# A change to a kernel

A Trainium2 kernel in raw Bass. Each change is traced through the code before it is run; then its result is given, and at the end why.

## The inputs

From the reference program:

~~~python
D_MODEL = 1024
BATCH = 1
SEQ = 512
DEPTH = 1
GDN_HEADS = 4
GDN_HEAD_DIM = 128
GDN_WIDTH = GDN_HEADS * GDN_HEAD_DIM
CONV_WIDTH = 4
GDN_CHUNK = 64
DSA_HEADS = 4
DSA_HEAD_DIM = 128
DSA_WIDTH = DSA_HEADS * DSA_HEAD_DIM
Q_RANK = 256
KV_RANK = 256
IDX_HEADS = 16
IDX_DIM = 64
IDX_TOPK_MAX = 256
Q_BLOCK = 128
REL_BUCKETS = 32
REL_MAX_DIST = 1024
PEER_HEADS = 8
PEER_KEYS = 128
PEER_EXPERTS = PEER_KEYS * PEER_KEYS
PEER_KEY_DIM = 256
PEER_TOPK = 16
PEER_BLOCK = 128
MIX_WIDTH = GDN_WIDTH + DSA_WIDTH
IN_SPLIT_SIZES = (GDN_WIDTH, GDN_WIDTH, GDN_WIDTH, GDN_WIDTH, GDN_HEADS, GDN_HEADS,
                  Q_RANK, KV_RANK, IDX_DIM, IDX_HEADS)
IN_WIDTH = sum(IN_SPLIT_SIZES)
EPS = 1e-6
F32 = jnp.float32
kernel_name = "hybrid_gdn_dsa_peer_block"
_drawn_inputs = setup_inputs
def setup_inputs(seed: int = 0) -> dict:
    key = jax.random.key(seed)
    ks = jax.random.split(key, 24)
    nrm = lambda k, shape, s: jax.random.normal(k, shape, F32) * s
    gain = lambda k, shape: 1.0 + 0.02 * jax.random.normal(k, shape, F32)
    dt = jnp.exp(jax.random.uniform(ks[4], (DEPTH, GDN_HEADS), F32, math.log(1e-3), math.log(1e-1)))
    return {
        "x": nrm(ks[0], (BATCH, SEQ, D_MODEL), 1.0),
        "ln1_g": gain(ks[1], (DEPTH, D_MODEL)),
        "w_in": nrm(ks[2], (DEPTH, D_MODEL, IN_WIDTH), D_MODEL ** -0.5),
        "conv_w": nrm(ks[3], (DEPTH, CONV_WIDTH, 3 * GDN_WIDTH), CONV_WIDTH ** -0.5),
        "a_log": jnp.log(jax.random.uniform(ks[5], (DEPTH, GDN_HEADS), F32, 1.0, 16.0)),
        "dt_bias": dt + jnp.log(-jnp.expm1(-dt)),
        "gdn_norm_g": gain(ks[6], (DEPTH, GDN_HEAD_DIM)),
        "q_norm_g": gain(ks[7], (DEPTH, Q_RANK)),
        "kv_norm_g": gain(ks[8], (DEPTH, KV_RANK)),
        "w_q_up": nrm(ks[9], (DEPTH, Q_RANK, DSA_WIDTH), Q_RANK ** -0.5),
        "w_qidx_up": nrm(ks[10], (DEPTH, Q_RANK, IDX_HEADS * IDX_DIM), Q_RANK ** -0.5),
        "w_kv_up": nrm(ks[11], (DEPTH, KV_RANK, 2 * DSA_WIDTH), KV_RANK ** -0.5),
        "idx_ln_g": gain(ks[12], (DEPTH, IDX_DIM)),
        "idx_ln_b": nrm(ks[13], (DEPTH, IDX_DIM), 0.02),
        "w_out": nrm(ks[14], (DEPTH, MIX_WIDTH, D_MODEL), MIX_WIDTH ** -0.5),
        "ln2_g": gain(ks[15], (DEPTH, D_MODEL)),
        "peer_w_query": nrm(ks[16], (DEPTH, D_MODEL, PEER_HEADS * PEER_KEY_DIM), D_MODEL ** -0.5),
        "peer_sub_keys_1": nrm(ks[17], (DEPTH, PEER_HEADS, PEER_KEYS, PEER_KEY_DIM // 2), (PEER_KEY_DIM // 2) ** -0.5),
        "peer_sub_keys_2": nrm(ks[18], (DEPTH, PEER_HEADS, PEER_KEYS, PEER_KEY_DIM // 2), (PEER_KEY_DIM // 2) ** -0.5),
        "peer_u": nrm(ks[19], (DEPTH, PEER_EXPERTS, D_MODEL), D_MODEL ** -0.5),
        "peer_v": nrm(ks[20], (DEPTH, PEER_EXPERTS, D_MODEL), PEER_HEADS ** -0.5),
        "rel_bias": nrm(ks[21], (REL_BUCKETS, DSA_HEADS), 0.5),
        "final_g": gain(ks[22], (D_MODEL,)),
    }
def setup_inputs(seed=0):
    import zlib
    import numpy as np
    out = dict(_drawn_inputs(seed))
    spreads = {}
    factors = {'gdn_norm_g': 21.178,
     'q_norm_g': 3.041,
     'kv_norm_g': 5.239,
     'idx_ln_g': 3.426,
     'idx_ln_b': 3.719,
     'final_g': 7.969,
     'ln2_g': 7.972}
    for name, (base, spread) in spreads.items():
        noise = np.random.default_rng([zlib.crc32(name.encode()), seed]).standard_normal(out[name].shape)
        drawn = base * np.exp(spread * noise) if base else spread * noise
        out[name] = __import__('jax').numpy.asarray(drawn.astype(out[name].dtype))
    for name, factor in factors.items():
        out[name] = (out[name] * factor).astype(out[name].dtype)
    return out
~~~

## The kernel

This version passes the check below. Parts that the changes do not touch are left out, as marked.

~~~python
from contextlib import ExitStack
import math
import numpy as np
import concourse.bass as bass
from concourse import mybir
F32 = mybir.dt.float32
F32R = mybir.dt.float32r
U32 = mybir.dt.uint32
BF16 = mybir.dt.bfloat16
ACT = mybir.ActivationFunctionType
ALU = mybir.AluOpType
AX = mybir.AxisListType
P = 128
T = 512
NB = T // P
D = 1024
DC = D // P
# ... lines 18 to 23 left out
TOPK = 128
BUCKETS = 32
PH, PK, PTOP = 8, 128, 16
CH = 32
# ... lines 28 to 33 stand in the diff
Z0, CQ0, CKV0, KI0, AB0 = 12, 16, 18, 20, 21
NPROJ = 22
NEG = -1e30
TAKEN = -3.0e38
# ... lines 38 to 41 left out
V_LN1, V_LN2, V_FIN, V_CONV, V_GDN, V_QN, V_KVN, V_IG, V_IB, V_EPS, V_ALOG, V_DTB, V_QK, V_ROWS, V_N = (
# ... lines 43 to 80 left out
class Tables:
# ... lines 82 to 84 left out
        self.bank = [outer.enter_context(nc.psum_tensor(f"bank{i}", [P, T], F32)) for i in range(6)]
        self.pair = outer.enter_context(nc.psum_tensor("bank67", [P, 2 * T], F32))
# ... lines 87 to 89 left out
    def sem(self, name):
        self.held.append(self.nc.alloc_semaphore(name=name))
        return self.held[-1]
# ... lines 93 to 109 left out
def project_stage(t, tag, w_d, n, source, gain, hi, lo, dest, add=None, side=None, y=None, fetch=None, then=None):
    nc = t.nc
    loaded = [t.sem(f"{tag}_loaded{s}") for s in range(2)]
    w_high, w_low, summed, stored, high, low, low_odd = (
        t.sem(f"{tag}_{k}") for k in ("w_high", "w_low", "summed", "stored", "high", "low", "low_odd"))
    side = side(stored) if side else {}
    if fetch:
        arrived, tables_in = [t.sem(f"{tag}_arrived{c}") for c in range(DC // 2)], t.sem(f"{tag}_tables_in")
        norm_cols = slice(0, (C_ONES + 1) * P)
    plain = ((0, 1, n // 2), lambda u, s, k: None)
    if gain is not None:
        squared, added, rooted, inverted, normed = (
            t.sem(f"{tag}_{k}") for k in ("squared", "added", "rooted", "inverted", "normed"))
    with ExitStack() as ctx:
        raw = ctx.enter_context(nc.sbuf_tensor(f"{tag}_raw", [P, 2, D], F32))
# ... lines 125 to 132 left out
        with nc.Block() as block:
            @block.sync
            def _(sp):
                def load(u, k):
                    for s in range(2):
                        if k:
                            sp.wait_ge(w_low, 2 * u + s - 1)
                        sp.dma_start(raw[:, s, :], w_d[2 * u + s]).then_inc(loaded[s], 16)
# ... lines 141 to 154 left out
            def _(act):
                a = nc.scalar.activation
                cuts, other = side.get("scalar", plain)
                def w_split(u, s, first):
# ... lines 159 to 161 left out
                    a(whi[:, s, :], raw[:, s, :], ACT.Copy).then_inc(w_high, 1)
                def store(u, s):
                    if add is None:
                        act.wait_ge(summed, 2 * u + s + 1)
                        a(dest(2 * u + s), t.bank[s][:], ACT.Copy).then_inc(stored, 1)
                def pair(u, k):
# ... lines 168 to 172 left out
                    if k == 0:
# ... lines 174 to 181 left out
                        for c in range(DC):
                            if gain is not None:
                                act.wait_ge(normed, c + 1)
                            a(hi[:, c, :], y[:, c, :], ACT.Copy).then_inc(high, 1)
# ... lines 186 to 258 left out
def convolution(t, proj, conv, sq, root):
    nc = t.nc
    taps, silu, squared, sumsq, rooted, inverted, normed = (
        t.sem("conv_" + k) for k in ("taps", "silu", "squared", "sumsq", "rooted", "inverted", "normed"))
# ... lines 263 to 317 left out
def mixer_stage(t, proj, conv, mix, wqi, a_in):
    nc = t.nc
    s = {n: t.sem("gdn_" + n) for n in (
# ... lines 321 to 325 left out
    s.update({n: t.sem("dsa_" + n) for n in (
# ... lines 327 to 340 left out
    with ExitStack() as ctx:
        def sb(name, shape):
            return ctx.enter_context(nc.sbuf_tensor("gdn_" + name, shape, F32))
# ... lines 344 to 389 left out
        with nc.Block() as block:
            @block.sync
            def _(sp):
# ... lines 393 to 402 left out
                sp.wait_ge(s["dots"], 3 * IH)
                for h in range(H):
                    sp.dma_start(slid[:, h, :], bass.AP(a_in["strip"].tensor, h * W, [[1, P], [1, T]])).then_inc(s["slid"], 16)
# ... lines 406 to 418 left out
            def _(dve):
# ... lines 420 to 557 left out
                for n in range(NCH):
# ... lines 559 to 566 left out
                    for part in range(2):
                        if part:
                            dve.wait_ge(s["ds"], n + 1)
# ... lines 570 to 609 left out
            def _(act):
                a = nc.scalar.activation
                def take_up(n):
# ... lines 613 to 618 left out
                    a(dest, bank[:], ACT.Copy).then_inc(s["up_out"], 1)
                def rectify(q):
                    S = (of_block(q)[0] + 1) * P
                    act.wait_ge(s["dots"], q + 1)
# ... lines 623 to 649 left out
                def turn(h):
                    act.wait_ge(s["a_t"], h + 1)
                    a(at[:, h, :], t.bank[5][:], ACT.Copy).then_inc(s["at"], 1)
# ... lines 653 to 667 left out
                for level in range(1, LEVELS):
                    for h in range(H):
                        act.wait_ge(s["x"], H * (level - 1) + h + 1)
                        a(x_w[:, h, :], t.bank[h % 2][:], ACT.Copy).then_inc(s["xs"], 1)
# ... lines 672 to 674 left out
                for h in range(H):
                    act.wait_ge(s["uw_t"], h + 1)
                    a(x_w[:, h, :], t.bank[4 + h % 2][:], ACT.Copy).then_inc(s["w"], 1)
                for q in range(IH, IH + 4):
                    rectify(q)
                for n in range(NCH):
# ... lines 681 to 683 left out
                    else:
                        h = n - 4
                        act.wait_ge(s["flip"], h + 1)
                        a(bias[:, h, :], t.bank[7][:], ACT.Copy).then_inc(s["bias"], 1)
                    act.wait_ge(s["out"], n + 1)
                    a(qk[:, 0:H, n * CHUNK:(n + 1) * CHUNK],
                      t.bank[5][:, 0:H * CHUNK].rearrange("p (h c) -> p h c", h=H), ACT.Copy).then_inc(s["o_copy"], 1)
# ... lines 691 to 706 left out
                def exps(u):
# ... lines 708 to 711 left out
                    a(pr[:, u % 4, 0:S], lg[:, u % 4, 0:S], ACT.Exp, bias=peak[:, u % 4:u % 4 + 1],
                      accum_out=total[:, u % 4:u % 4 + 1]).then_inc(s["exp"], 1)
                def store(u):
                    b, h = units[u]
                    act.wait_ge(s["pv"], u + 1)
                    a(mix[:, H + h, b * P:(b + 1) * P], t.bank[6 + u % 2][:, 0:P], ACT.Copy).then_inc(s["mixed"], 1)
                exps(0)
                exps(1)
                for u, (b, h) in enumerate(units):
# ... lines 721 to 724 left out
                    a(prt[:, u % 4, 0:S], t.bank[4 + u % 2][:, 0:S], ACT.Copy).then_inc(s["turned"], 1)
# ... lines 726 to 731 left out
            def _(pe):
# ... lines 733 to 801 left out
                def index_dots(q):
# ... lines 803 to 817 left out
                    mm(bank[:, 0:S], up_idx[i // 2][rows, b * P:(b + 1) * P], keys_i[rows, 0:S],
                       start=True, stop=True).then_inc(s["dots"], 1)
# ... lines 820 to 886 left out
                for n in range(NCH):
# ... lines 888 to 900 left out
                    last.then_inc(s["ds"], 1)
# ... lines 902 to 954 left out
                for u, (b, h) in enumerate(units):
# ... lines 956 to 962 left out
                    last.then_inc(s["prob_t"], 1)
                    if u:
                        if u == 1:
# ... lines 966 to 989 stand in the diff
        act_s = sb("act", [P, 4, TD])
        u_hi, u_lo = sb("u_hi", [P, 2, D], F32R), sb("u_lo", [P, 2, D], F32R)
        size = 2 * PH * P
        keys, qb = (early[:, k * size:(k + 1) * size].rearrange("p (a b) -> p a b", b=P) for k in range(2))
        SLOTS = PH * PTOP
        halves = early[:, 2 * size:4 * size].bitcast(BF16)
        mask = halves[:, 0:SLOTS * PTOP].rearrange("p (n a) -> p n a", a=PTOP)
        prod = halves[:, SLOTS * PTOP:3 * SLOTS * PTOP].rearrange("p (s n a) -> p s n a", s=2, a=PTOP)
        val = sb("val", [P, 2, PH, PTOP])
        num = sb("num", [P, 2, PH, PTOP], U32)
        pos, top = sb("pos", [P, PH, PTOP], U32), sb("top", [P, PH, PTOP])
        soft = sb("soft", [P, PH, PTOP])
        work = sb("work", [P, 2, PK])
        cand, cwork = sb("cand", [P, PH, CANDS]), sb("cwork", [P, CANDS])
        num_f = sb("num_f", [P, 2, PH, PTOP])
        step1, second = sb("step1", [P, PH, 2, PTOP // 2], BF16), sb("second", [P, PH, PTOP], BF16)
        pos_two, col_two = sb("pos_two", [P, SLOTS, 2], BF16), sb("col_two", [P, SLOTS, 2], BF16)
# ... lines 1007 to 1015 stand in the diff
        piece = sb("piece", [P, 3, TD, 2], BF16)
        iota = sb("iota", [P, P], BF16)
# ... lines 1018 to 1024 stand in the diff
                for j in range(BODY):
                    step(0, i, j, i == 0)
            for j in range(BODY):
                step(1, 0, j, True)
            with eng.Fori(1, BODIES[1]) as i:
                for j in range(BODY):
                    step(1, i, j, False)
            for j in range(BODY):
                step(2, 0, j, True)
        def number(phase, i, j):
            return START[phase] + BODY * i + j
        def turn(phase, i, j):
            return START[phase] // 4 + BODY // 4 * i + j // 4
        def tokens(i):
            return slice(OWN * P, (OWN + 1) * P) if i == 0 else slice((i - 1) * P, i * P)
        def low_wait(eng, phase, i, j):
            if phase == 0:
                eng.wait_ge(u_low, number(phase, i, j) + 1)
            else:
                eng.wait_ge(u_low_late, number(phase, i, j) + 1 - START[1])
        with nc.Block() as block:
            @block.sync
            def _(sp):
                def load(e, par):
                    sp.dma_start(raw[:, par, :], u_d[e]).then_inc(ld_u[par], 16)
                def store(e, par):
                    sp.wait_ge(active, e + 1)
                    sp.dma_start(active_d[e], act_s[:, par, :]).then_inc(kept_a[par], 16)
                def four(i, late, base):
                    for par in range(4):
                        e = 4 * i + par
                        sp.wait_ge(u_low_late if late else u_low, e - 3 - base)
# ... lines 1057 to 1063 left out
                with sp.Fori(2, START[1] // 4 + 1) as i:
                    four(i, False, 0)
                with sp.Fori(START[1] // 4 + 1, N // 4) as i:
# ... lines 1067 to 1069 left out
                sp.dma_start(ahead["gate"][:, 0], gates_d[:, :, 0:8, :]).then_inc(ahead["g"][0], 16)
                for e in range(4):
                    sp.wait_ge(kept_a[e], 16)
                    sp.dma_start(ahead["act"][:, e, :], active_d[e]).then_inc(ahead["w"][e], 16)
                for e in range(4):
                    sp.wait_ge(u_low_late, N - START[1] - 3 + e)
                    sp.dma_start(raw[:, e, :], v_d[:, e, :]).then_inc(ahead["v"][e], 16)
# ... lines 1077 to 1079 left out
                for par in range(4):
                    sp.wait_ge(kept_a[par], 16 * (N // 4))
            @block.scalar
            def _(act):
                a = nc.scalar.activation
                def gelu(e, par, uses):
# ... lines 1086 to 1088 left out
                    a(act_s[:, par, :], t.bank[par % 2][:, 0:TD], ACT.Gelu).then_inc(active, 1)
                def send(i, j):
                    chunk, half = (j - 3) // 4, (j - 3) % 4
                    if half == 0:
                        act.wait_ge(s["moved"], 2 * (BODY * i + j + 1))
# ... lines 1094 to 1097 left out
                def move(i, j, head):
# ... lines 1099 to 1101 left out
                    for g in range(2):
                        act.wait_ge(s["placed"], 2 * at + g + 1)
                        col = j % 4 * TOK + 4 * g
                        a(table[:, chunk % 2, :, col:col + 4],
                          t.bank[2 + 2 * (j % 2) + g][:].rearrange("p (n e) -> p e n", n=4),
                          ACT.Copy).then_inc(s["moved"], 1)
# ... lines 1108 to 1110 left out
                def keep_slots(i, bank):
                    act.wait_ge(s["slots_t"], i)
                    cols = tokens(i)
                    for k in range(2):
                        a(slot[:, cols, k, :], bank[:, k * P:(k + 1) * P].unsqueeze(2).to_broadcast([P, P, 2]), ACT.Copy)
                    chosen = bank[:, 2 * P:3 * P]
                    a(piece[:, 0, cols, :], chosen.unsqueeze(2).to_broadcast([P, P, 2]), ACT.Copy)
                    a(gate[:, cols], chosen, ACT.Copy).then_inc(s["slots"], 1)
                def step(phase, i, j, head):
                    e = number(phase, i, j)
                    if phase == 0 and j == 0 and i:
                        act.wait_ge(s["scores"], PH * i)
                        a(qb, qy[:, :, tokens(i)], ACT.Copy).then_inc(s["picked"], 1)
                    act.wait_ge(ld_u[j % 4], 16 * (turn(phase, i, j) + 1))
# ... lines 1125 to 1127 left out
                    a(u_hi[:, j % 2, :], raw[:, j % 4, :], ACT.Copy).then_inc(u_high, 1)
                    if not fresh:
                        old = not (head and phase == 0 and j < 6)
                        gelu(e - 2, (j - 2) % 4, turn(phase, i, j - 2) if old else None)
# ... lines 1132 to 1139 left out
                    if phase == 1:
                        if j >= 2:
                            move(i, j - 2, head)
                        elif not head:
                            move(i - 1, BODY + j - 2, False)
                        if j >= 2 and not (head and j < 5):
                            send(i, j - 2)
                        elif j < 2 and not head:
                            send(i - 1, BODY + j - 2)
                    if phase == 2:
                        if j < 2:
                            move(BODIES[1] - 1, BODY + j - 2, False)
                        if 1 <= j < 3:
                            send(BODIES[1] - 1, BODY + j - 2)
# ... lines 1154 to 1173 stand in the diff
                pool.wait_ge(s["turned"], 1)
                gather(0)
# ... lines 1176 to 1182 stand in the diff
            @block.vector
            def _(dve):
                d = nc.vector
                links = [0]
# ... lines 1187 to 1190 left out
                def low(e, j):
                    dve.wait_ge(u_high, e + 1)
                    d.tensor_tensor(u_lo[:, j % 2, :], raw[:, j % 4, :], u_hi[:, j % 2, :].bitcast(F32),
                                    ALU.subtract).then_inc(u_low_late, 1)
# ... lines 1195 to 1203 stand in the diff
                    for h in range(PH):
                        u = PH * i + h
                        dve.wait_ge(s["scores"], u + 1)
                        sc = [t.bank[2 + h % 4][:, side * PK:(side + 1) * PK] for side in range(2)]
# ... lines 1208 to 1219 left out
                        if i:
                            early_dot(DOTS[0] * (i - 1) + h)
                            if h == 1:
                                finish(i - 1)
                def best_pairs(i):
                    for at, (a0, a1, wide) in zip(STARTS_OF, CAND_ROWS):
                        n = a1 - a0
                        last = d.tensor_tensor(
                            cand[:, :, at:at + n * wide].rearrange("p h (a b) -> p h a b", a=n),
                            val[:, 0, :, a0:a1].unsqueeze(3).to_broadcast([P, PH, n, wide]),
                            val[:, 1, :, 0:wide].unsqueeze(2).to_broadcast([P, PH, n, wide]), ALU.add)
                    link(last)
                    for h in range(PH):
                        link(d.max(top[:, h, 0:8], cand[:, h, :]))
                        d.max_index(pos[:, h, 0:8], top[:, h, 0:8], cand[:, h, :])
# ... lines 1235 to 1242 stand in the diff
                    link(d.tensor_tensor(ap[..., 0:width], ap[..., 0:width], ap[..., width:2 * width], ALU.add))
                def list_experts(i):
                    flat = lambda ap: ap.rearrange("p (k two) -> p k two", two=2).unsqueeze(1).to_broadcast(
                        [P, SLOTS, PTOP // 2, 2])
                    pairs_of = lambda ap: ap.unsqueeze(2).to_broadcast([P, SLOTS, PTOP // 2, 2])
                    per_head = lambda ap: ap.unsqueeze(2).to_broadcast([P, PH, PTOP, PTOP])
                    by_head = lambda ap: ap.rearrange("p (h k) a -> p h k a", h=PH)
                    d.tensor_copy(pos_two[:], pos[:].rearrange("p h k -> p (h k)").unsqueeze(2).to_broadcast([P, SLOTS, 2]))
# ... lines 1251 to 1255 left out
                    d.tensor_copy(step1[:, :, 0, 0:1], one[:, :, 0, 0:1])
                    link(d.tensor_tensor(mask.rearrange("p n (k two) -> p n k two", two=2), pairs_of(pos_two[:]),
                                         flat(rows[:, 0, :]), ALU.is_ge))
                    d.tensor_tensor(by_head(prod[:, 0]), by_head(mask),
# ... lines 1260 to 1268 stand in the diff
                    link(d.tensor_tensor(col_two[:], pos_two[:], out[:, 1, :].unsqueeze(2).to_broadcast([P, SLOTS, 2]),
# ... lines 1270 to 1279 stand in the diff
                def finish(i):
                    dve.wait_ge(s["exps"], i + 1)
                    link(d.tensor_reduce(total[:], soft[:], AX.X, ALU.add))
                    link(d.reciprocal(total[:], total[:]))
                    gates_out = out[:, 3, :] if i else gate_own[:]
                    d.tensor_tensor(gates_out.rearrange("p (h k) -> p h k", h=PH), soft[:],
                                    total[:].unsqueeze(2).to_broadcast([P, PH, PTOP]), ALU.mult).then_inc(s["chosen"], 1)
# ... lines 1287 to 1293 left out
                def hots(i, j, head):
                    at = BODY * i + j
                    if not (head and j < 2):
                        dve.wait_ge(s["placed"], 2 * (at - 1))
                    pairs_of = lambda ap, n: ap.unsqueeze(2).to_broadcast([P, n, P // 2, 2])
                    row = iota[:].rearrange("p (k two) -> p k two", two=2).unsqueeze(1).to_broadcast(
                        [P, 2 * TOK, P // 2, 2])
                    d.tensor_tensor(hot[:, j % 2].rearrange("p n s (k two) -> p (n s) k two", two=2), row,
                                    pairs_of(slot[:, bass.ds(at * TOK, TOK)].rearrange("p n s two -> p (n s) two"),
                                             2 * TOK), ALU.is_equal).then_inc(s["hots"], 1)
                    dve.wait_ge(s["hots"], at + 1)
                    for k in range(3):
                        last = d.tensor_tensor(
                            gated[:, j % 2, k].rearrange("p n (k two) -> p n k two", two=2),
                            hot[:, j % 2, :, 1, :].rearrange("p n (k two) -> p n k two", two=2),
                            pairs_of(piece[:, k, bass.ds(at * TOK, TOK), :], TOK), ALU.mult)
                    last.then_inc(s["hot"], 1)
                d.tensor_copy(iota[:], t.c(C_IOTA))
                link(d.tensor_copy(rows[:].rearrange("p a b -> p (a b)"), t.vec[:, V_ROWS:V_ROWS + 2 * PTOP]))
# ... lines 1313 to 1320 left out
                def step(phase, i, j, head):
# ... lines 1322 to 1328 left out
                    if phase == 1:
                        hots(i, j, head)
                    per = DOTS[phase]
                    for q in range(per * j // BODY, per * (j + 1) // BODY):
                        column = FIRST_DOT[phase] + per * i + q
                        landed = 16 * (FIRST_DOT[phase] // RING + per // RING * i + q // RING + 1)
                        take_dot(column, q % RING, landed)
                for j in range(BODY):
                    step(1, 0, j, True)
                with dve.Fori(1, BODIES[1]) as i:
                    for j in range(BODY):
                        step(1, i, j, False)
# ... lines 1341 to 1347 stand in the diff
                pe.wait_ge(keys_in, 16)
                def turn_slots(i, bank):
                    pe.wait_ge(s["chosen"], i + 1)
                    for k, row in enumerate((0, 2, 3)):
                        last = nc.tensor.transpose(bank[:, k * P:(k + 1) * P], out[:, row, :], t.c(C_ID))
                    last.then_inc(s["slots_t"], 1)
                def step(phase, i, j, head):
                    e = number(phase, i, j)
                    if phase == 0 and j < PH:
# ... lines 1357 to 1359 left out
                        if not (head and h < 4):
                            pe.wait_ge(s["taken"], PH * i + h - 3)
                        if i == 3 and h == 1:
                            pe.wait_ge(s["slots"], 1)
                        for side in range(2):
                            k = 2 * h + side
                            last = mm(t.bank[2 + h % 4][:, side * PK:(side + 1) * PK],
                                      qb[:, k, :] if i else qy[:, k, tokens(0)],
                                      keys[:, k, :], start=True, stop=True)
                        last.then_inc(s["scores"], 1)
                    if phase == 0 and head and j == 2:
                        for c in range(DC):
                            last = nc.tensor.transpose(h_tok[:, c * P:(c + 1) * P],
# ... lines 1373 to 1375 left out
                    if not (head and phase == 0 and j < 2):
                        pe.wait_ge(active, e - 1)
                    bank = t.bank[j % 2][:, 0:TD]
                    for c in range(DC):
                        cols = slice(c * P, (c + 1) * P)
                        mm(bank, u_hi[:, j % 2, cols], hi[:, c, 0:TD], start=c == 0, stop=False)
                        mm(bank, u_hi[:, j % 2, cols], lo[:, c, 0:TD], start=False, stop=False)
                        last = mm(bank, u_lo[:, j % 2, cols], hi[:, c, 0:TD], start=False, stop=c == DC - 1)
                    last.then_inc(first, 1)
                    if phase == 0 and i >= 2 and j == 9:
                        pe.wait_ge(s["taken"], PH * i + 6)
                        turn_slots(i - 1, t.bank[3])
                    if phase == 1 and head and j == 3:
                        pe.wait_ge(s["moved"], 3)
                        turn_slots(NB - 1, t.bank[4])
                        pe.wait_ge(s["slots"], NB - 1)
                    if phase == 1:
                        at = BODY * i + j
                        if head and j == 0:
                            pe.wait_ge(s["slots"], NB - 2)
                        pe.wait_ge(s["hot"], at + 1)
                        for g in range(2):
                            if not (head and j < 2):
                                pe.wait_ge(s["moved"], 2 * at + g - 3)
                            for n in range(4):
                                tok = 4 * g + n
                                for k in range(3):
                                    last = mm(t.bank[2 + 2 * (j % 2) + g][:, n * P:(n + 1) * P],
                                              hot[:, j % 2, tok, 0, :], gated[:, j % 2, k, tok, :],
                                              start=k == 0, stop=k == 2)
                            last.then_inc(s["placed"], 1)
                run(pe, step)
def value_stage(t, raw, v_d, gates_d, active_d, w_own, ahead):
    nc = t.nc
    N = PK
# ... lines 1411 to 1416 stand in the diff
        def sb(name, shape, dt=F32):
            return ctx.enter_context(nc.sbuf_tensor("va_" + name, shape, dt))
        v_hi, v_lo = sb("v_hi", [P, 2, D], F32R), sb("v_lo", [P, 2, D], F32R)
# ... lines 1420 to 1431 stand in the diff
                def eight(i, z, head):
                    u = 2 * i + z
                    if not (isinstance(i, int) and i == 0):
                        sp.wait_ge(gated, 8 * u - 8)
                    if not head:
                        sp.dma_start(gate[:, z], gates_d[:, :, bass.ds(8 * u, 8), :]).then_inc(ld_g[z], 16)
                    for k in range(4 if head else 0, 8):
                        e, j = 8 * u + k, k % 4
                        sp.wait_ge(v_low, e - 3)
                        sp.dma_start(raw[:, j, :], v_d[:, e, :]).then_inc(ld_v[j], 16)
                        sp.wait_ge(gated, e - 3)
                        sp.dma_start(act_s[:, j, :], active_d[e]).then_inc(ld_w[j], 16)
                run(sp, eight)
            @block.scalar
            def _(act):
                def eight(i, z, head):
                    u = 2 * i + z
                    for k in range(8):
                        e, j, par = 8 * u + k, k % 4, k % 2
                        act.wait_ge(ld_v[j], 16 * (2 * u + k // 4 + 1))
                        if not (head and k < 2):
                            act.wait_ge(second, e - 1)
# ... lines 1454 to 1465 stand in the diff
                    nc.vector.tensor_tensor(out, a, high.bitcast(F32), ALU.subtract).then_inc(done, 1)
                def eight(i, z, head):
                    u = 2 * i + z
                    dve.wait_ge(ld_g[z], 16 * (i + 1))
                    for k in range(8):
# ... lines 1471 to 1475 left out
                        chunks = [ap.rearrange("p (c n) -> p c n", n=CH) for ap in (w[:, par, :], act_s[:, j, :])]
                        nc.vector.tensor_tensor(chunks[0], chunks[1], gate[:, z, :, k, :], ALU.mult).then_inc(gated, 1)
                        dve.wait_ge(v_high, e + 1)
# ... lines 1479 to 1484 stand in the diff
                        nc.vector.scalar_tensor_tensor(own[:], ring[:, j, :], w_own[:, bass.ds(e, 1)], own[:],
# ... lines 1486 to 1492 stand in the diff
                def tile(e, j, start=False, stop=False):
                    pe.wait_ge(v_low, e + 1)
                    pe.wait_ge(w_low, e + 1)
                    for d in range(DC):
                        bank, cols = t.bank[d][:, 0:TD], slice(d * P, (d + 1) * P)
# ... lines 1498 to 1503 left out
                with pe.Fori(1, N // 2 - 1) as i:
                    tile(2 * i, 0)
                    tile(2 * i + 1, 1)
                tile(N - 2, 0)
                tile(N - 1, 1, stop=True)
                pe.wait_ge(added, N)
                for d in range(DC):
                    nc.tensor.transpose(t.bank[d][:, OWN * P:(OWN + 1) * P], own[:, d * P:(d + 1) * P], t.c(C_ID))
def final_stage(t, x, gain, out_d):
    nc = t.nc
    added, squared, summed, logged, inverted, normed, stored = (
        t.sem(f"final_{n}") for n in ("added", "squared", "summed", "logged", "inverted", "normed", "stored"))
    with ExitStack() as ctx:
        sq = ctx.enter_context(nc.sbuf_tensor("final_sq", [P, DC, T], F32))
        y = ctx.enter_context(nc.sbuf_tensor("final_y", [P, DC, T], F32))
        log = ctx.enter_context(nc.sbuf_tensor("final_log", [P, T], F32))
        inv = ctx.enter_context(nc.sbuf_tensor("final_inv", [P, T], F32))
        with nc.Block() as block:
# ... lines 1522 to 1528 left out
            def _(act):
# ... lines 1530 to 1534 left out
                a(log[:], t.bank[0][:], ACT.Ln, scale=1.0 / D, bias=t.vec[:, V_EPS:V_EPS + 1]).then_inc(logged, 1)
# ... lines 1536 to 1545 left out
            def _(dve):
                for c in range(DC):
                    nc.vector.tensor_tensor(x[:, c, :], x[:, c, :], t.bank[c][:], ALU.add).then_inc(added, 1)
                dve.wait_ge(added, DC)
                dve.wait_ge(inverted, 1)
# ... lines 1551 to 1561 stand in the diff
                out=ring[:, k % RING, :], out_offset=None, in_=v_rows,
                in_offset=bass.IndirectOffsetOnAxis(ap=eidx[:, k:k + 1], axis=0)).then_inc(rows_in[k % RING], 16)
# ... lines 1564 to 1569 stand in the diff
    with ExitStack() as outer:
        t = Tables(nc, outer)
        x = outer.enter_context(nc.sbuf_tensor("x_stream", [P, DC, T], F32))
        with ExitStack() as mixers:
            mix = mixers.enter_context(nc.sbuf_tensor("mix", [P, 2 * H, T], F32))
            with ExitStack() as inner:
                proj = inner.enter_context(nc.sbuf_tensor("proj", [P, NPROJ, PAD + T + 1], F32))
                wqi = inner.enter_context(nc.sbuf_tensor("w_qidx", [P, 2, IH * IDIM], F32))
                with ExitStack() as gdn:
                    conv = gdn.enter_context(nc.sbuf_tensor("conv", [P, QKV_T, T], F32))
                    zeroed = t.sem("pad_zeroed")
                    with nc.Block() as block:
                        @block.vector
                        def _(dve):
                            nc.vector.memset(proj[:, :, 0:PAD], 0.0).then_inc(zeroed, 1)
                    with ExitStack() as split:
                        hi = split.enter_context(nc.sbuf_tensor("h1_hi", [P, DC, T], F32R))
                        lo = split.enter_context(nc.sbuf_tensor("h1_lo", [P, DC, T], F32R))
                        h1 = split.enter_context(nc.sbuf_tensor("h1", [P, DC, T], F32))
                        conv_root = split.enter_context(nc.sbuf_tensor("conv_root", [P, 2, T], F32))
                        project_stage(t, "in", a["w_in"], NPROJ, x, V_LN1, hi, lo, lambda i: proj[:, i, PAD:PAD + T],
                                      side=convolution(t, proj, conv, h1, conv_root), y=h1, fetch=(a["x"], a["constants"], a["vectors"]))
                    mixer_stage(t, proj, conv, mix, wqi, a)
            with ExitStack() as split:
                hi = split.enter_context(nc.sbuf_tensor("mix_hi", [P, DC, T], F32R))
                lo = split.enter_context(nc.sbuf_tensor("mix_lo", [P, DC, T], F32R))
                project_stage(t, "out", a["w_out"], DC, mix, None, hi, lo, lambda i: x[:, i, :],
                              add=lambda i: x[:, i, :])
        t.free_semaphores()
        with ExitStack() as peer:
            eidx = peer.enter_context(nc.sbuf_tensor("own_experts", [P, PH * PTOP], U32))
            w_own = peer.enter_context(nc.sbuf_tensor("own_weights", [P, PH * PTOP], F32))
            hi = peer.enter_context(nc.sbuf_tensor("h2_hi", [P, DC, T], F32R))
            lo = peer.enter_context(nc.sbuf_tensor("h2_lo", [P, DC, T], F32R))
# ... lines 1604 to 1619 stand in the diff
    return np.ascontiguousarray(w.reshape(DC, P, n, P).transpose(2, 1, 0, 3)).reshape(n, P, D)
def layout(inputs):
    f = {k: np.asarray(v) for k, v in inputs.items()}
    w_in = f["w_in"][0]
# ... lines 1624 to 1626 left out
    cols = [w_in[:, 0:ab], w_in[:, rest:idx], w_in[:, idx:idx + IDIM], w_in[:, idx:idx + IDIM],
            w_in[:, ab:rest], w_in[:, idx + IDIM:], np.zeros((D, P - 2 * H - IH), np.float32)]
    vec = np.zeros((P, V_N), np.float32)
    vec[:, V_LN1:V_LN1 + DC] = f["ln1_g"][0].reshape(DC, P).T
    vec[:, V_LN2:V_LN2 + DC] = f["ln2_g"][0].reshape(DC, P).T
# ... lines 1632 to 1643 left out
    vec[:, V_ROWS:V_ROWS + 2 * PTOP] = row_tables()
    keys = np.stack([f["peer_sub_keys_1"][0], f["peer_sub_keys_2"][0]], axis=1)
    return {
        "x": np.ascontiguousarray(f["x"][0].T.reshape(DC, P, T).transpose(1, 0, 2)),
        "constants": constants(), "vectors": vec, "buckets": bucket_rows(),
        "w_in": tiles(np.concatenate(cols, axis=1), NPROJ),
# ... lines 1650 to 1654 left out
        "w_query": tiles(f["peer_w_query"][0], 2 * PH),
        "keys": np.ascontiguousarray(keys.reshape(2 * PH, PK, P).transpose(2, 0, 1)),
        "u": np.ascontiguousarray(f["peer_u"][0].reshape(PK, PK, DC, P).transpose(1, 3, 2, 0)).reshape(PK, P, D),
        "u_rows": f["peer_u"][0],
        "v": f["peer_v"][0].reshape(PK, PK, D),
    }
def kernel(**inputs):
# ... lines 1662 to 1668 left out
    a["active"] = nc.dram_tensor("active_scratch", (PK, P, TD), F32).ap()
    a["gates"] = nc.dram_tensor("gates_scratch", (P, TD // CH, PK, CH), F32).ap()
# ... lines 1671 to 1674 left out
~~~

## The check

Each version is built for the chip and then run in the instruction-level simulator with its race detector on. The run must end, and the outputs must be finite and agree with the reference within bounds. A version can fail by a data race, a semaphore race, a deadlock, NaN or inf, wrong values, a read of memory that it has not written, or a refusal by the build. The simulator fills memory that was never written with NaN and refuses most reads of bytes that still belong to an earlier tile.

## Change 1, to the kernel above

~~~diff
--- before.py
+++ after.py
@@ -28,6 +28,7 @@
 EPS = 1e-6
 PAD = CONV - 1
 OWN = NB - 1
+EARLY_DOTS = 104
 DENSE = NB - 1
 TD = DENSE * P
 QKV_T = 3 * H
@@ -966,24 +967,24 @@
                             pe.wait_ge(s["olog"], H)
                         values(u - 1)
                 values(len(units) - 1)
-def route_stage(t, qy, y, hi, lo, raw, early, u_d, u_rows, gates_d, active_d, v_d, eidx, w_own, ahead):
+def route_stage(t, qy, y, hi, lo, raw, early, u_d, gates_d, active_d, v_d, eidx, w_own, ahead):
     nc = t.nc
     N = PK
     BODY, BODIES = 16, (4, DENSE, 1)
     START = (0, 64, 112)
     TOK = 8
     RING = 4
-    DOTS = (16, 16, 32)
+    DOTS = (16, 16, 8)
     FIRST_DOT = (0, 48, 96)
-    ld_u, keys_in = ahead["u"], ahead["keys"]
+    ld_u, keys_in, rows_in, dot = (ahead[k] for k in ("u", "keys", "u_rows", "dot"))
+    ring, dots, waste, gelu_own, gate_own = (ahead[k] for k in ("u_ring", "dots", "waste", "gelu_own", "gate_own"))
     kept_a = [t.sem(f"rt_active_stored{i}") for i in range(4)]
     sent = [t.sem(f"rt_chunk_sent{i}") for i in range(2)]
-    rows_in = [t.sem(f"rt_rows_in{i}") for i in range(RING)]
     u_high, u_low, u_low_late, first, active = (
         t.sem("rt_" + k) for k in ("u_high", "u_low", "u_low_late", "first", "active"))
     s = {n: t.sem("rt_" + n) for n in (
         "chain", "picked", "scores", "taken", "tops", "exps", "listed", "chosen", "turned", "slots_t", "slots",
-        "iota", "hots", "hot", "placed", "moved", "dot", "gelu")}
+        "iota", "hots", "hot", "placed", "moved", "gelu", "kept")}
     with ExitStack() as ctx:
         def sb(name, shape, dt=F32):
             return ctx.enter_context(nc.sbuf_tensor("rt_" + name, shape, dt))
@@ -1007,9 +1008,6 @@
         rows = sb("rows", [P, 2, PTOP], BF16)
         total = sb("total", [P, PH])
         out = sb("out", [P, 4, SLOTS])
-        gate_own = sb("gate_own", [P, SLOTS])
-        dots, gelu_own = sb("dots", [P, SLOTS]), sb("gelu_own", [P, SLOTS])
-        waste = sb("waste", [P, D], BF16)
         h_tok = t.pair
         slot = sb("slot", [P, TD, 2, 2], BF16)
         gate, rest = sb("gate", [P, TD]), sb("rest", [P, P])
@@ -1018,7 +1016,6 @@
         spare = qy[:].rearrange("p a b -> p (a b)").bitcast(BF16)
         hot = spare[:, 0:4 * TOK * P].rearrange("p (z n k e) -> p z n k e", z=2, n=TOK, k=2)
         gated = spare[:, 4 * TOK * P:10 * TOK * P].rearrange("p (z k n e) -> p z k n e", z=2, k=3, n=TOK)
-        ring = y[:].rearrange("p (r c) t -> p r (c t)", r=RING)
         table = early[:].rearrange("p (z e n) -> p z e n", z=2, e=PK)
         def run(eng, step):
             for i in range(BODIES[0]):
@@ -1154,20 +1151,18 @@
                 run(act, step)
                 gelu(N - 2, 2, N // 4 - 1)
                 gelu(N - 1, 3, N // 4 - 1)
-                act.wait_ge(s["dot"], SLOTS)
-                a(gelu_own[:], dots[:], ACT.Gelu).then_inc(s["gelu"], 1)
+                act.wait_ge(s["placed"], 2 * BODY * BODIES[1])
+                act.wait_ge(dot, EARLY_DOTS)
+                a(ahead["h_tok"], h_tok[:], ACT.Copy).then_inc(s["kept"], 1)
+                a(gelu_own[:, 0:EARLY_DOTS], dots[:, 0:EARLY_DOTS], ACT.Gelu).then_inc(s["gelu"], 1)
+                act.wait_ge(s["kept"], 1)
             @block.gpsimd
             def _(pool):
                 def low(e):
                     pool.wait_ge(u_high, e + 1)
                     nc.gpsimd.tensor_tensor(u_lo[:, e % 2, :], raw[:, e % 4, :], u_hi[:, e % 2, :].bitcast(F32),
                                             ALU.subtract).then_inc(u_low, 1)
-                def gather(k):
-                    if k >= RING:
-                        pool.wait_ge(s["dot"], k - RING + 1)
-                    nc.gpsimd.indirect_dma_start(
-                        out=ring[:, k % RING, :], out_offset=None, in_=u_rows,
-                        in_offset=bass.IndirectOffsetOnAxis(ap=eidx[:, k:k + 1], axis=0)).then_inc(rows_in[k % RING], 16)
+                gather = ahead["gather_u"]
                 for e in range(BODY + 1):
                     low(e)
                 pool.wait_ge(s["listed"], 1)
@@ -1176,7 +1171,7 @@
                 for e in range(BODY + 1, START[1]):
                     low(e)
                     gather(e - BODY)
-                for k in range(START[1] - BODY, SLOTS):
+                for k in range(START[1] - BODY, EARLY_DOTS + RING):
                     gather(k)
                 pool.wait_ge(s["placed"], 2 * BODY * BODIES[1])
                 ahead["gather"](range(RING))
@@ -1195,9 +1190,9 @@
                 def take_dot(k, r, landed):
                     dve.wait_ge(rows_in[r], landed)
                     if not (isinstance(k, int) and k == 0):
-                        dve.wait_ge(s["dot"], k)
+                        dve.wait_ge(dot, k)
                     d.scalar_tensor_tensor(waste[:], ring[:, r, :], 1.0, h_tok[:], ALU.mult, ALU.mult,
-                                           accum_out=dots[:, bass.ds(k, 1)]).then_inc(s["dot"], 1)
+                                           accum_out=dots[:, bass.ds(k, 1)]).then_inc(dot, 1)
                 def early_dot(k):
                     take_dot(k, k % RING, 16 * (k // RING + 1))
                 def best_keys(i):
@@ -1235,8 +1230,8 @@
                         link(d.match_replace(cwork[:], top[:, h, 0:8], cand[:, h, :], TAKEN))
                         link(d.max(top[:, h, 8:16], cwork[:]))
                         link(d.max_index(pos[:, h, 8:16], top[:, h, 8:16], cwork[:]))
-                        if i:
-                            early_dot(DOTS[0] * (i - 1) + PH + h)
+                        if i and h % 2:
+                            early_dot(DOTS[0] * (i - 1) + PH + h // 2)
                     d.tensor_tensor(soft[:], top[:], top[:, :, 0:1].to_broadcast([P, PH, PTOP]),
                                     ALU.subtract).then_inc(s["tops"], 1)
                 def halve(ap, width):
@@ -1260,9 +1255,12 @@
                                     per_head(step1[:].rearrange("p h e m -> p h (e m)")), ALU.mult)
                     link(d.tensor_tensor(prod[:, 1].rearrange("p n (k two) -> p n k two", two=2),
                                          mask.rearrange("p n (k two) -> p n k two", two=2), flat(rows[:, 1, :]), ALU.mult))
+                    own_dot = lambda q: early_dot(DOTS[0] * (i - 1) + PH + PH // 2 + q) if i else None
+                    own_dot(0)
                     both = prod.rearrange("p s n a -> p (s n) a")
                     halve(both, 8)
                     halve(both, 4)
+                    own_dot(1)
                     if i >= 2:
                         dve.wait_ge(s["slots_t"], i - 1)
                     link(d.tensor_reduce(out[:, 0:2, :].rearrange("p s n -> p (s n)"), both[..., 0:4], AX.X, ALU.add))
@@ -1270,10 +1268,12 @@
                                          ALU.subtract))
                     link(d.tensor_tensor(mask.rearrange("p n (k two) -> p n k two", two=2), pairs_of(col_two[:]),
                                          flat(iota[:, 0:PTOP]), ALU.is_equal))
+                    own_dot(2)
                     link(d.tensor_tensor(by_head(prod[:, 0]), by_head(mask), per_head(second[:]), ALU.mult))
                     halve(prod[:, 0], 8)
                     halve(prod[:, 0], 4)
                     link(d.tensor_reduce(out[:, 2, :], prod[:, 0, :, 0:4], AX.X, ALU.add))
+                    own_dot(3)
                     if i == 0:
                         d.scalar_tensor_tensor(eidx[:], out[:, 0, :], float(PK), out[:, 2, :],
                                                ALU.mult, ALU.add).then_inc(s["listed"], 1)
@@ -1341,7 +1341,7 @@
                 for j in range(BODY):
                     step(2, 0, j, True)
                 dve.wait_ge(s["gelu"], 1)
-                d.tensor_tensor(w_own[:], gelu_own[:], gate_own[:], ALU.mult)
+                d.tensor_tensor(w_own[:, 0:EARLY_DOTS], gelu_own[:, 0:EARLY_DOTS], gate_own[:, 0:EARLY_DOTS], ALU.mult)
             @block.tensor
             def _(pe):
                 mm = nc.tensor.matmul
@@ -1411,6 +1411,11 @@
     RING = 4
     ld_v, ld_w, ld_g, rows_in = (ahead[k] for k in ("v", "w", "g", "rows"))
     gate, act_s, ring = (ahead[k] for k in ("gate", "act", "ring"))
+    u_ring, u_rows_in, dot, h_tok = (ahead[k] for k in ("u_ring", "u_rows", "dot", "h_tok"))
+    dots, waste, gelu_own, gate_own = (ahead[k] for k in ("dots", "waste", "gelu_own", "gate_own"))
+    late_gelu = t.sem("va_late_gelu")
+    SLOTS = PH * PTOP
+    LATE = 4 * (SLOTS - EARLY_DOTS)
     v_high, v_low, gated, w_high, w_low, second, added, zeroed = (
         t.sem("va_" + k) for k in ("v_high", "v_low", "gated", "w_high", "w_low", "second", "added", "zeroed"))
     with ExitStack() as ctx:
@@ -1420,12 +1425,16 @@
         w = sb("w", [P, 2, TD])
         w_hi, w_lo = sb("w_hi", [P, 2, TD], F32R), sb("w_lo", [P, 2, TD], F32R)
         own = sb("own", [P, D])
-        def run(eng, body):
+        def run(eng, body, between=None):
             body(0, 0, True)
             body(0, 1, False)
-            with eng.Fori(1, N // 16) as i:
+            with eng.Fori(1, LATE // 16) as i:
                 body(i, 0, False)
                 body(i, 1, False)
+            for u in range(LATE // 8, N // 8):
+                if between:
+                    between(u)
+                body(u // 2, u % 2, False)
         with nc.Block() as block:
             @block.sync
             def _(sp):
@@ -1454,12 +1463,20 @@
                         nc.scalar.activation(v_hi[:, par, :], raw[:, j, :], ACT.Copy).then_inc(v_high, 1)
                         act.wait_ge(gated, e + 1)
                         nc.scalar.activation(w_hi[:, par, :], w[:, par, :], ACT.Copy).then_inc(w_high, 1)
-                run(act, eight)
+                def gelus(u):
+                    if u == LATE // 8:
+                        act.wait_ge(dot, SLOTS)
+                        late = slice(EARLY_DOTS, SLOTS)
+                        nc.scalar.activation(gelu_own[:, late], dots[:, late], ACT.Gelu).then_inc(late_gelu, 1)
+                run(act, eight, gelus)
             @block.gpsimd
             def _(pool):
                 for k in range(RING, N):
                     pool.wait_ge(added, k - RING + 1)
                     ahead["gather"]([k])
+                    m = EARLY_DOTS + RING + (k - RING) // 4
+                    if k % 4 == 0 and m < SLOTS:
+                        ahead["gather_u"](m)
             @block.vector
             def _(dve):
                 def minus(out, a, high, done):
@@ -1479,6 +1496,13 @@
                         minus(v_lo[:, par, :], raw[:, j, :], v_hi[:, par, :], v_low)
                         dve.wait_ge(w_high, e + 1)
                         minus(w_lo[:, par, :], w[:, par, :], w_hi[:, par, :], w_low)
+                        if k % 4 == 0 and not (isinstance(i, int) and 8 * u >= LATE):
+                            r = 2 * z + k // 4
+                            column = EARLY_DOTS + 2 * u + k // 4
+                            dve.wait_ge(u_rows_in[r], 16 * (EARLY_DOTS // RING + i + 1))
+                            dve.wait_ge(dot, column)
+                            nc.vector.scalar_tensor_tensor(waste[:], u_ring[:, r, :], 1.0, h_tok, ALU.mult, ALU.mult,
+                                                           accum_out=dots[:, bass.ds(column, 1)]).then_inc(dot, 1)
                         dve.wait_ge(rows_in[j], 16 * turn)
                         if not (head and k == 0):
                             dve.wait_ge(added, e)
@@ -1486,7 +1510,13 @@
                                                        ALU.mult, ALU.add).then_inc(added, 1)
                 nc.vector.memset(own[:], 0.0).then_inc(zeroed, 1)
                 dve.wait_ge(zeroed, 1)
-                run(dve, eight)
+                def weights(u):
+                    if u == LATE // 8 + 1:
+                        dve.wait_ge(late_gelu, 1)
+                        late = slice(EARLY_DOTS, SLOTS)
+                        nc.vector.tensor_tensor(w_own[:, late], gelu_own[:, late], gate_own[:, late], ALU.mult).then_inc(zeroed, 1)
+                        dve.wait_ge(zeroed, 2)
+                run(dve, eight, weights)
             @block.tensor
             def _(pe):
                 mm = nc.tensor.matmul
@@ -1551,11 +1581,20 @@
                 for c in range(DC):
                     nc.vector.scalar_tensor_tensor(y[:, c, :], x[:, c, :], t.vec[:, gain + c:gain + c + 1],
                                                    inv[:], ALU.mult, ALU.mult).then_inc(normed, 1)
-def peer_buffers(t, qy, early, v_rows, eidx):
+def peer_buffers(t, sb, qy, early, y, u_rows, v_rows, eidx):
     RING = 4
     gates = 2 * TD // CH * 8 * CH
     ring = qy[:, 0:2 * RING, :].rearrange("p (r c) t -> p r (c t)", r=RING)
     rows_in = [t.sem(f"va_rows_in{i}") for i in range(RING)]
+    u_ring = y[:].rearrange("p (r c) t -> p r (c t)", r=RING)
+    u_rows_in = [t.sem(f"rt_rows_in{i}") for i in range(RING)]
+    dot = t.sem("rt_dot")
+    def gather_u(k):
+        if k >= RING:
+            t.nc.gpsimd.wait_ge(dot, k - RING + 1)
+        t.nc.gpsimd.indirect_dma_start(
+            out=u_ring[:, k % RING, :], out_offset=None, in_=u_rows,
+            in_offset=bass.IndirectOffsetOnAxis(ap=eidx[:, k:k + 1], axis=0)).then_inc(u_rows_in[k % RING], 16)
     def gather(ks):
         for k in ks:
             t.nc.gpsimd.indirect_dma_start(
@@ -1564,6 +1603,10 @@
     return {"u": [t.sem(f"rt_u_loaded{i}") for i in range(4)], "keys": t.sem("rt_keys"),
             "v": [t.sem(f"va_v_loaded{i}") for i in range(4)], "w": [t.sem(f"va_w_loaded{i}") for i in range(4)],
             "g": [t.sem(f"va_gates_loaded{i}") for i in range(2)], "rows": rows_in, "ring": ring, "gather": gather,
+            "u_ring": u_ring, "u_rows": u_rows_in, "dot": dot, "gather_u": gather_u,
+            "h_tok": qy[:, 12:14, :].rearrange("p c t -> p (c t)"), "waste": sb("own_waste", [P, D], BF16),
+            "dots": sb("own_dots", [P, PH * PTOP], F32), "gelu_own": sb("own_gelu", [P, PH * PTOP], F32),
+            "gate_own": sb("own_gates", [P, PH * PTOP], F32),
             "gate": early[:, 0:gates].rearrange("p (z c k n) -> p z c k n", z=2, c=TD // CH, k=8),
             "act": early[:, gates:gates + 4 * TD].rearrange("p (j n) -> p j n", j=4)}
 def build(nc, a):
@@ -1604,16 +1647,15 @@
             qy = peer.enter_context(nc.sbuf_tensor("qy", [P, 2 * PH, T], F32))
             raw = peer.enter_context(nc.sbuf_tensor("raw", [P, 4, D], F32))
             early = peer.enter_context(nc.sbuf_tensor("early", [P, 2 * PK * CH], F32))
-            ahead = peer_buffers(t, qy, early, a["v"].rearrange("a b d -> (a b) d"), eidx)
+            y = peer.enter_context(nc.sbuf_tensor("h2", [P, DC, T], F32))
+            ahead = peer_buffers(t, lambda name, shape, dt: peer.enter_context(nc.sbuf_tensor(name, shape, dt)), qy, early, y,
+                                 a["u_rows"], a["v"].rearrange("a b d -> (a b) d"), eidx)
             def first_tiles(sp):
                 sp.dma_start(early[:, 0:2 * PH * P], a["keys"].rearrange("p a b -> p (a b)")).then_inc(ahead["keys"], 16)
                 for e in range(4):
                     sp.dma_start(raw[:, e, :], a["u"][e]).then_inc(ahead["u"][e], 16)
-            with ExitStack() as route:
-                y = route.enter_context(nc.sbuf_tensor("h2", [P, DC, T], F32))
-                project_stage(t, "query", a["w_query"], 2 * PH, x, V_LN2, hi, lo, lambda i: qy[:, i, :], y=y, then=first_tiles)
-                route_stage(t, qy, y, hi, lo, raw, early, a["u"], a["u_rows"], a["gates"], a["active"], a["v"], eidx, w_own,
-                            ahead)
+            project_stage(t, "query", a["w_query"], 2 * PH, x, V_LN2, hi, lo, lambda i: qy[:, i, :], y=y, then=first_tiles)
+            route_stage(t, qy, y, hi, lo, raw, early, a["u"], a["gates"], a["active"], a["v"], eidx, w_own, ahead)
             value_stage(t, raw, a["v"], a["gates"], a["active"], w_own, ahead)
         final_stage(t, x, V_FIN, a["out"])
 def tiles(w, n):
~~~

### Trace

1. Hunks in order.
- `EARLY_DOTS = 104` is new.
- The route signature loses `u_rows`. `DOTS` becomes `(16, 16, 8)`. `ring`, `dots`, `waste`, `gelu_own`, `gate_own`, `dot` and `rows_in` now come from `ahead`, and semaphore `kept` is added.
- The Act tail copies `h_tok` (the PSUM pair) to `ahead["h_tok"]` and takes gelu over 104 columns.
- Pool gathers `u` rows up to k = 107.
- Four early dots per round move from `best_pairs` into `list_experts` as `own_dot(0..3)`.
- `w_own` gets columns 0:104 in route.
- The value stage gets `LATE = 96`, a split loop with a hook, 24 late dots, a late gelu and late weights. Pool there issues `gather_u(m)`.
- `peer_buffers` allocates the tiles, and `y` moves to the peer scope.

2. Dot numbering in phase 0. Round 0 issues none (`if i` everywhere). Round 1: `best_keys` gives columns 0..7, `best_pairs` at h = 1, 3, 5, 7 gives 8 + h//2 = 8..11, and `own_dot` q gives 8 + 4 + q = 12..15. Rounds 2 and 3 give 16..31 and 32..47, so phase 1 starts at 48 = `FIRST_DOT[1]`. Three bodies of 16 reach 95. In phase 2, `8*j//16` to `8*(j+1)//16` gives one dot at each odd j, columns 96..103, with landed = 16*(24 + 0 + q//4 + 1), the right ring turn. Total 104, as the constant says.

3. Can the moved dots deadlock? Pool runs `low(e)` then `gather(e - BODY)`, which needs dot ≥ k-3. In round i, column 16(i-1)+12 is gathered after `low(16i+12)` and needs dot 16(i-1)+9, given during `best_pairs`. Between `own_dot(1)` and `own_dot(2)` the Vector engine waits `slots_t ≥ i-1`. PE supplies it at j == 9 after `taken ≥ PH*i+6`, which belongs to `best_keys`, and after `chosen ≥ i`, given by `finish(i-1)` at h == 1. PE reaching j = 9 needs `low(16i+9)`, which sits behind `gather(16(i-1)+8)`, needing dot 16(i-1)+5, again from `best_keys`. Scores for head h come at PE step j = h, ahead of that step's matmuls. Column 16(i-1)+15 needs `low(16i+15)` and dot 16(i-1)+12, the end of `best_pairs`. At the next round's first step, `gather(16i)` wants dot 16i-3, which `own_dot(0)` gives. No printed wait closes a cycle; Act's lines 1132 to 1139 are left out.

4. Do the inserted dots break a linked chain in `list_experts`? They write only `waste` and `dots` and read `ring` and `h_tok`. Each neighbour that reads a predecessor still has the predecessor's `link` before it; for example `link(d.tensor_reduce(out[:, 2, :]...` precedes `own_dot(3)`, and `eidx` follows. `waste` is rewritten only after `dve.wait_ge(dot, k)`. The chain is intact.

5. The Act tail reads PSUM banks 6 and 7. Could this collide with the Vector dots reading the same pair? The skill's page "PSUM — Partial Sum Buffer" counts read against read as a collision. Act waits `dot ≥ EARLY_DOTS`, and column 103 is the last route dot, so the Vector reads have ended. PE writes the pair only in the `h_tok` transposes of phase 0, before `placed` reaches 96. In the value stage PE rewrites these banks; `act.wait_ge(s["kept"], 1)` makes the copy complete before the block ends.

6. The destination is `qy[:, 12:14, :]`, 1024 fp32. `hot` and `gated` take 10*8*128 = 10240 bf16 = 5120 fp32, chunks 0..9. The value ring takes chunks 0..7. Nothing printed overlaps 12..13 later. Scores read `qy` in phase 0, and `act.wait_ge(s["placed"], 96)` puts PE past that. The Act copies from `qy` to `qb` are announced through `picked` and precede PE scores. This write is ordered.

7. Tail circularity: Act waits for dot 104. Those dots need gathers up to 103, which need dots up to 100 and no Act tail. Gathers 104..107 need dots 101..104, all given in phase 2. `dve.wait_ge(s["gelu"], 1)` comes after the dots. The order resolves.

8. Loop split in the value stage. `run` covers u = 0, 1, then i = 1..5 (u = 2..11), then u = 12..15 with `body(u // 2, u % 2, False)`; all 16 groups. Sync uses the same bodies without a hook, and PE keeps its own loop. Late dots run unless i is an int and 8u ≥ 96, so u = 0..11 with k = 0, 4: columns 104 + 2u + k//4, from 104 to 127.
Slot check: u = 2i+z, so column mod 4 = 2z + k//4 = r. Row count check: column//4 = 26+i, and the wait is 16*(26+i+1). For column 104, slot 0 has received k = 0, 4, ..., 104, which is 27 gathers = 432 = 16*27. For column 127, i = 5, z = 1, the wait is 16*32 on slot 3, filled by k = 127. Exact.

9. Pool in the value stage. At k = 4t, m = 107 + t. For k = 4, m = 108 waits dot 105; column 104 is issued at e = 0 before `added` 1, which Pool has already waited for. For t, `added ≥ 4t-3` implies e = 4(t-1) ran, with dot column 103+t before it, giving dot 104+t = m-3. So `gather_u` never stalls unserved. Row 108 is consumed at e = 16, long after its issue. The last is m = 127 at k = 80, consumed at e = 92, with `gather` 80 needing only `added` 77. No cycle, and the slot reuse is covered by the same dot wait.

10. Late gelu. Act at u = 12 waits dot 128; column 127 is at u = 11, k = 4, for which Act has already issued its body 11. The Vector engine waits `late_gelu` before body 13, whose first column is e = 104 = `EARLY_DOTS`. `zeroed` goes to 2 and is waited, so `w_own[:, 104:128]` is complete before its first pointer-scalar use at e = 104. Columns 0..103 are written by route. Every column is written before reading.

11. Operands. The late dot has `u_ring` and `h_tok` in SBUF, both from partition 0 and so in the same quadrant, which the skill's page "VectorE: DVE Perf Modes" asks of two SBUF inputs to avoid its hang. `h_tok` in value is an AP and is passed unsliced. `dots` and `waste` are tensors indexed with brackets. The early dot has one PSUM input.

12. Lifetimes and space. `y` now outlives route, so `u_ring` is live in value. The tiles from route still total the same inside route. Value gains about 19.5 KiB (y and own tiles), but its printed tiles are smaller than route's printed set. The query projection gains 3.5 KiB against unseen totals. Two more semaphores are allocated. No sum near the limit can be formed.

13. Weighing: counts, slots, waits and buffers agree on every trip. The riskiest new access is the late dots reading `u_ring` across the stage boundary, closed by `dve.wait_ge(u_rows_in[r], 16 * (EARLY_DOTS // RING + i + 1))`. The remaining doubt is left-out lines and space in the projection. The forecast is a pass.

Verdict before the run: it passes the check (chance of passing: 87 in 100).

### Result

The version passed the check. It also gave the right result on a Trainium2 chip.

## Why change 1 passed

A near version failed with a data race:

~~~text
PsumBankConflict: PSUM bank conflict (core 0): Activation READ(bank67) and the earlier DVE READ(bank67) both use PSUM bank 6, partitions 0-31, and nothing orders them: the earlier instruction is DVE instruction #1524 and engine Activation is only synchronized with DVE instructions through #1523.
[cut]
~~~

From that version to this one:

~~~diff
--- before.py
+++ after.py
@@ -1153,6 +1153,6 @@
                 gelu(N - 1, 3, N // 4 - 1)
                 act.wait_ge(s["placed"], 2 * BODY * BODIES[1])
+                act.wait_ge(dot, EARLY_DOTS)
                 a(ahead["h_tok"], h_tok[:], ACT.Copy).then_inc(s["kept"], 1)
-                act.wait_ge(dot, EARLY_DOTS)
                 a(gelu_own[:, 0:EARLY_DOTS], dots[:, 0:EARLY_DOTS], ACT.Gelu).then_inc(s["gelu"], 1)
                 act.wait_ge(s["kept"], 1)
~~~

The riskiest place is the new Act read of the PSUM pair, `a(ahead["h_tok"], h_tok[:], ACT.Copy)`. The Vector engine's `take_dot` reads the same `h_tok` in every dot, and with `DOTS` ending in 8, columns 96 to 103 run in phase 2. The wait above the copy, `act.wait_ge(s["placed"], 2 * BODY * BODIES[1])`, is for 96, the end of phase 1's placements, so it orders none of those eight dots. What orders all eight is `act.wait_ge(dot, EARLY_DOTS)`: each dot increments `dot` on completion, and column 103 brings it to 104.

The near version has the same two lines in the other order: copy first, wait second. Its message reports an Activation READ of `bank67` unordered with an earlier DVE READ in bank 6, instruction #1524, with synchronization only through #1523. The message names no source lines, but the versions differ only in this order, so the pair is this copy and a dot that the wait covers, likely one of phase 2.

Two reads suffice: the message shows that the checker rejects them, and the skill's PSUM page says the chip raises `PSUM_COLLISION` for two engines on one bank and quadrant, reads against reads included. The near version on a chip: not run. The passing version gave the right result there.

The trace in hindsight. Step 5 decided it: it asked about the Act read against the Vector reads, applied the read-against-read rule and closed it with `act.wait_ge(dot, EARLY_DOTS)`, the very line whose position separates the near version. Step 7 showed that this wait cannot stall. The counts recount: phase 2's eight dots are columns 96 to 103, and gathers up to 107 need at most dot 104. Step 3 left lines 1132 to 1139 open, step 6's remark on `picked` relies on a PE wait that is not printed, and step 12 could form no space total; the passing build and run settle the space doubt and found no fault in the left-out lines.

To carry over. When a change lets a second engine read a PSUM tile that another engine still reads, check that a wait on the last earlier reader's completion stands before the new read, not merely before its later consumer; two reads of one bank and quadrant already conflict.
